# A change to a kernel

A Trainium2 kernel in raw Bass. Each change is traced through the code before it is run; then its result is given, and at the end why.

## The inputs

From the reference program:

~~~python
D_MODEL = 1024
BATCH = 1
SEQ = 1024
DEPTH = 2
DEC_BATCH = 8
DEC_SEQ = 8
PAST_LEN = 8192
PAGE_SIZE = 128
N_EVEN = (DEPTH + 1) // 2
N_ODD = DEPTH // 2
HEAD_DIM = 64
SB_HEADS = 8
SB_WIDTH = SB_HEADS * HEAD_DIM
SB_BLOCK = 128
SSM_WIDTH = D_MODEL // 2
SSM_GROUP = 16
SSM_GROUPS = SSM_WIDTH // SSM_GROUP
SSM_STATE = 64
DIL_PATTERNS = ((128, 1), (512, 4), (2048, 16))
DIL_HEADS = 4
DIL_WIDTH = DIL_HEADS * HEAD_DIM
DIL_BLOCK = 128
ML_HEADS = 4
ML_HEAD_DIM = 128
ML_WIDTH = ML_HEADS * ML_HEAD_DIM
ML_CHUNK = 64
D_FF = 4 * D_MODEL
ROPE_THETA = 10000.0
LN_EPS = 1e-5
DN_ALPHA = (2 * DEPTH) ** 0.25
DN_BETA = (8 * DEPTH) ** -0.25
EVEN_IN = 3 * SB_WIDTH + SSM_WIDTH
EVEN_OUT = SB_WIDTH + SSM_WIDTH
ODD_IN = 3 * len(DIL_PATTERNS) * DIL_WIDTH + 4 * ML_WIDTH + 2 * ML_HEADS
ODD_OUT = DIL_WIDTH + ML_WIDTH
kernel_name = "hybrid_sb_s5_dilated_mlstm_step"
~~~

The reference program's inputs, by name, type and shape:

~~~text
x_prompt: float32 [1, 1024, 1024]
x_sample: float32 [8, 8, 1024]
cache_sb_kv: float32 [1, 640, 128, 2, 8, 64]
state_ssm: float32 [1, 8, 2, 32, 64]
cache_dil0_kv: float32 [1, 8, 128, 2, 4, 64]
cache_dil1_kv: float32 [1, 8, 512, 2, 4, 64]
cache_dil2_kv: float32 [1, 8, 2048, 2, 4, 64]
state_mlstm_c: float32 [1, 8, 4, 128, 128]
state_mlstm_n: float32 [1, 8, 4, 128]
state_mlstm_m: float32 [1, 8, 4]
page_table: int32 [8, 64]
w_in_even: float32 [1, 1024, 2048]
w_out_even: float32 [1, 1024, 1024]
sb_bias: float32 [1, 8]
ssm_lambda_re: float32 [1, 32, 64]
ssm_lambda_im: float32 [1, 32, 64]
ssm_log_dt: float32 [1, 32]
ssm_b_re: float32 [1, 32, 64, 16]
ssm_b_im: float32 [1, 32, 64, 16]
ssm_c_re: float32 [1, 32, 16, 64]
ssm_c_im: float32 [1, 32, 16, 64]
ssm_d: float32 [1, 32, 16]
ssm_w_glu: float32 [1, 512, 512]
w_in_odd: float32 [1, 1024, 4360]
w_out_odd: float32 [1, 768, 1024]
mlstm_b_if: float32 [1, 2, 4]
ln_mix_g: float32 [2, 1024]
ln_mix_b: float32 [2, 1024]
ln_ffn_g: float32 [2, 1024]
ln_ffn_b: float32 [2, 1024]
ffn_w1: float32 [2, 1024, 4096]
ffn_w2: float32 [2, 4096, 1024]
~~~

## The kernel

This version passes the check below. Parts that the changes do not touch are left out, as marked.

~~~python
from contextlib import ExitStack
import numpy as np
import concourse.bass as bass
import concourse.mybir as mybir
F32 = mybir.dt.float32
I32 = mybir.dt.int32
F32R = mybir.dt.float32r
ALU = mybir.AluOpType
ACT = mybir.ActivationFunctionType
AX = mybir.AxisListType
P = 128
SEQ = 1024
DB, DS = 8, 8
NSMP = DB * DS
NT = SEQ + NSMP
D = 1024
KD = D // P
# ... lines 18 to 23 left out
SBH, HD = 8, 64
# ... lines 25 to 31 left out
class Kernel:
# ... lines 33 to 42 left out
    def new_xT(self, name, ctx):
        self.xT_at = next_left(self.nc)
        self.xT = ctx.enter_context(self.nc.sbuf_tensor(name, [P, KD, NT], F32))
    def high_xT(self, name):
        return self.nc.alloc_sbuf_tensor_at(name, [P, KD, NT], F32R, offset=self.xT_at)
    def sem(self, name):
        self.sems.append(self.nc.alloc_semaphore(name))
        return self.sems[-1]
# ... lines 51 to 61 left out
    def __init__(self, K, name, shape, source, side="right", at=None):
        self.K, self.source, self.ctx = K, source, ExitStack()
# ... lines 64 to 79 left out
    def __init__(self, eng, sem, base=0):
        self.eng, self.sem, self.n, self.base = eng, sem, 0, base
# ... lines 82 to 100 left out
def norm_and_turn(K, tag, gain=None, bias=None, outs=None, parts=None, ahead=None, spill=None):
# ... lines 102 to 105 left out
    with ExitStack() as ctx:
        sb = lambda name, shape: ctx.enter_context(nc.sbuf_tensor(f"{tag}_{name}", shape, F32))
# ... lines 108 to 114 left out
        with nc.Block() as block:
# ... lines 116 to 128 left out
            def _(v):
# ... lines 130 to 147 left out
                def copy_out(t):
                    r = rows_of(t)
                    if low is not None:
                        for h in range(2):
                            v.wait_ge(high, 2 * t + h + 1)
                            f, cols = slice(4 * h, 4 * h + 4), slice(t * P, t * P + r)
# ... lines 154 to 218 left out
def project_even(K, T, xH, xL):
# ... lines 220 to 222 left out
    with ExitStack() as ctx:
        sb = lambda name, shape, dt=F32: ctx.enter_context(nc.sbuf_tensor("pe_" + name, shape, dt))
        raw = [sb(f"raw{i}", [P, KD, HALF]) for i in range(2)]
        wH, wL = ([sb(f"{n}{i}", [P, KD, HALF], F32R) for i in range(2)] for n in ("wh", "wl"))
        kn = sb("kn", [P, 2, 512])
# ... lines 228 to 234 left out
        units = []
# ... lines 236 to 335 left out
def stick_prompt(K, T, I, space):
# ... lines 337 to 341 left out
    with ExitStack() as ctx:
        sb = lambda name, shape: ctx.enter_context(nc.sbuf_tensor("sp_" + name, shape, F32))
        zs, l, wT = sb("z", [P, ZS - 4, SEQ]), sb("l", [P, LS, SEQ]), sb("wT", [P, TS, SEQ])
        z = [zs[:, i] for i in range(ZS - 4)] + [K.xT[:, 4 + i, 0:SEQ] for i in range(4)]
        hide, bias, less, none = sb("hide", [P, P]), sb("bias", [P, SBH]), sb("less", [P, SBH]), sb("none", [P, 1])
# ... lines 347 to 510 left out
        self.K = K
        sb = lambda name, shape, dt=F32: ctx.enter_context(K.nc.sbuf_tensor("si_" + name, shape, dt, side="right"))
        self.table = sb("table", [1, DB * NPAGES], I32)
        self.bias, self.mask = sb("bias", [P, 1]), sb("mask", [P, 2, 4, NSMP])
# ... lines 515 to 525 left out
        for c, b, at, src in row_blocks():
# ... lines 527 to 531 left out
        for c, b, at, src in row_blocks():
# ... lines 533 to 546 left out
def stick_sample(K, T, I, factors):
    nc, io = K.nc, K.io
    with ExitStack() as ctx:
        sb = lambda name, shape, dt=F32: ctx.enter_context(nc.sbuf_tensor("ss_" + name, shape, dt))
        more = sb("kv", [P, LOOSE, 4, 2 * HW])
        I.kv += [more[:, i] for i in range(LOOSE)]
        kv, kv_loaded, bias, mask, hmask, sel = I.kv, I.kv_loaded, I.bias, I.mask, I.hmask, I.sel
# ... lines 554 to 785 left out
SG, SC, SS = 32, 16, 64
SJ = SG * SS // P
# ... lines 788 to 794 left out
LC = DS
# ... lines 796 to 801 left out
        self.K = K
        sb = lambda name, shape: ctx.enter_context(K.nc.sbuf_tensor("s5i_" + name, shape, F32, side="right"))
# ... lines 804 to 808 left out
        io, ld = self.K.io, self.loaded
        flat = lambda n: io[n][0].rearrange("g p -> (g p)").rearrange("(j p) -> p j", p=P)
        with self.K.nc.allow_non_contiguous_dma(reason="small"):
# ... lines 812 to 819 left out
class SpaceFactors:
    def __init__(self, K, I, ctx):
        self.K, self.I = K, I
        sb = lambda name, shape: ctx.enter_context(K.nc.sbuf_tensor("s5f_" + name, shape, F32))
# ... lines 824 to 833 left out
        (dt, lrdt, mag, m8, den, rden, am1, t0, t1, t2, gr, gi, th, n_, red, ab, sn, cs_) = self.parts()
# ... lines 835 to 839 left out
        a.activation(m8, lrdt, ACT.Exp, scale=float(LC)).then_inc(self.mag_set, 1)
# ... lines 841 to 845 left out
    def vector(self, v):
        (dt, lrdt, mag, m8, den, rden, am1, t0, t1, t2, gr, gi, th, n_, red, ab, sn, cs_) = self.parts()
# ... lines 848 to 851 left out
        step = Chain(v, own)
# ... lines 853 to 910 left out
        while m < LC:
            er, ei = pw[:, 0, 1:m + 1, :], pw[:, 1, 1:m + 1, :]
# ... lines 913 to 924 left out
        while m < NCH:
            nj = min(SJ, QUARTER * NCH // m)
            for j in range(0, SJ, nj):
                js = slice(j, j + nj)
                er, ei = E[:, 0, js, 0:m], E[:, 1, js, 0:m]
# ... lines 930 to 940 left out
def state_space(K, T, I, F):
# ... lines 942 to 944 left out
    with ExitStack() as ctx:
        sb = lambda name, shape, dt=F32: ctx.enter_context(nc.sbuf_tensor("s5_" + name, shape, dt))
# ... lines 947 to 960 left out
        W = LC * SJ * SC
# ... lines 962 to 964 left out
        G = [g.rearrange("p (r n) -> p r n", r=2) for g in (work[:, 0, 0:2 * QUARTER * NCH],
# ... lines 966 to 974 left out
        with nc.Block() as block:
# ... lines 976 to 1000 left out
            def _(a):
# ... lines 1002 to 1016 left out
                a.activation(h0[:, 1], src[:, 1], ACT.Copy, scale=-1.0).then_inc(S["h0"], 1)
                a.wait_ge(S["h0"], 2)
                a.sem_inc(S["h0"], 1)
# ... lines 1020 to 1035 left out
            def _(v):
# ... lines 1037 to 1046 left out
                for r, (x, y, op, sem) in enumerate(((0, 1, ALU.subtract, S["wr"]), (1, 0, ALU.add, S["wi"]))):
# ... lines 1048 to 1051 left out
                    v.sem_inc(sem, 1)
                def output_weights():
# ... lines 1054 to 1064 left out
                    v.sem_inc(S["ca"], 1)
                quarter = lambda a: a.rearrange("p (j k) -> p j k", j=QUARTER)
                pa, pb = (ring[:, n, :] for n in range(2))
                def forward(q):
                    js = slice(QUARTER * q, QUARTER * (q + 1))
                    er, ei = E[:, 0, js, :], E[:, 1, js, :]
# ... lines 1071 to 1090 left out
                def back(q):
                    js = slice(QUARTER * q, QUARTER * (q + 1))
                    er, ei = E[:, 0, js, :], E[:, 1, js, :]
# ... lines 1094 to 1103 left out
                    v.sem_inc(S["Hn"], 1)
# ... lines 1105 to 1111 left out
                def sample_finals():
# ... lines 1113 to 1124 left out
                    v.sem_inc(S["fin"], 1)
# ... lines 1126 to 1131 left out
                v.sem_inc(S["lastr"], 1)
# ... lines 1133 to 1229 left out
def gate_and_project(K, T, ahead):
    nc, io = K.nc, K.io
    with ExitStack() as ctx:
        sb = lambda name, shape: ctx.enter_context(nc.sbuf_tensor("gp_" + name, shape, F32))
        wg, sq, y = sb("wg", [P, 4, 512]), sb("sq", [P, 4, NT]), sb("y", [P, 4, NT])
        banks = [ctx.enter_context(nc.psum_tensor(f"gp_b{i}", [P, 512], F32)) for i in range(8)]
        ld, cubic, sig, gelu, done, gates, fin = (K.sem("gp_" + n) for n in ("ld", "cub", "sig", "gelu", "done", "gate", "fin"))
        units = [(s, f) for s in range(3) for f in range(4)]
# ... lines 1238 to 1240 left out
        with nc.Block() as block:
# ... lines 1242 to 1269 left out
            def _(a):
                for s in range(3):
                    a.wait_ge(cubic, s + 1)
                    c = sq[:, :, tokens(s)]
                    a.activation(c, c, ACT.Sigmoid, scale=float(GELU_A * GELU_B)).then_inc(sig, 1)
# ... lines 1275 to 1291 left out
def project_and_norm(K, tag, weights, kt, residual, gain, bias, high_part, low, ahead, given=None, high_w=None):
    nc, io = K.nc, K.io
    LAG = 2
    with ExitStack() as ctx:
        sb = lambda name, shape: ctx.enter_context(nc.sbuf_tensor(f"{tag}_{name}", shape, F32))
# ... lines 1297 to 1308 left out
        with nc.Block() as block:
            @block.sync
            def _(sp):
# ... lines 1312 to 1318 left out
                sp.dma_start(gb[:, 1, :], bias.partition_broadcast(P)).then_inc(gb_loaded, 16)
# ... lines 1320 to 1362 left out
            def _(v):
                step = Chain(v, steps)
                def add(t):
# ... lines 1366 to 1372 left out
                    for c in range(2):
                        cols = slice(c * 512, (c + 1) * 512)
# ... lines 1375 to 1378 left out
                        v.bn_stats(stats[0:r, t, c, :], K.x[0:r, t, cols]).then_inc(steps, 1)
# ... lines 1380 to 1394 left out
                def split_low(t):
                    r = rows_of(t)
                    for h in range(2):
                        v.wait_ge(high, 2 * t + h + 1)
                        f, cols = slice(4 * h, 4 * h + 4), slice(t * P, t * P + r)
                        v.tensor_tensor(low[:, f, cols], turn_b[(2 * t + h) % 4][:, :, 0:r], high_part[:, f, cols].bitcast(F32),
                                        ALU.subtract).then_inc(split, 1)
                def low_tile(t):
                    ts = slice(t * P, t * P + rows_of(t))
                    v.wait_ge(x_high, t + 1)
                    v.tensor_tensor(high_part[:, 0:kt, ts], K.xT[:, 0:kt, ts], low[:, 0:kt, ts].bitcast(F32), ALU.subtract).then_inc(x_split, 1)
# ... lines 1406 to 1435 left out
            def _(a):
                def high_tile(t):
                    ts = slice(t * P, t * P + rows_of(t))
                    a.activation(low[:, 0:kt, ts], K.xT[:, 0:kt, ts], ACT.Copy).then_inc(x_high, 1)
# ... lines 1440 to 1446 left out
                for t in range(TT + LAG):
                    if high_w and t + 2 < TT:
                        high_tile(t + 2)
                    if t < TT:
                        r = rows_of(t)
                        a.wait_ge(agg_ready, t + 1)
                        a.activation(std[0:r, t:t + 1], agg[0:r, t, 1:2], ACT.Sqrt, bias=K.eps[0:r, :]).then_inc(std_ready, 1)
# ... lines 1454 to 1467 left out
def feed_forward(K, tag, layer, xH, xL, first_w1, gain, bias, rows, ahead=None):
# ... lines 1469 to 1475 left out
    with ExitStack() as ctx:
        sb = lambda name, shape, dt=F32: ctx.enter_context(nc.sbuf_tensor(f"{tag}_{name}", shape, dt))
# ... lines 1478 to 1514 left out
        first = lambda i, c: isinstance(i, int) and i == 0 and c == 0
        final = lambda i, c: isinstance(i, int) and 2 * i + c == NFC - 1
        with nc.Block() as block:
# ... lines 1518 to 1617 left out
            def _(a):
# ... lines 1619 to 1625 left out
                a.sem_inc(w1_high, 1)
# ... lines 1627 to 1645 left out
                def keep_turned(t):
                    r = rows_of(t)
                    for q in range(2 if t < LATE else 1):
                        n = 2 * t + q
                        a.wait_ge(turned, n + 1)
                        for f in range(4):
                            k = 4 * q + f
                            ins = a.activation(turned_to(t, k), up_b[n % 4][:, f * P:f * P + r], ACT.Identity,
                                               bias=gcol[:, 1, k:k + 1], scale=gcol[:, 0, k:k + 1])
# ... lines 1655 to 1657 left out
                for t in range(TT + LAG):
                    if t < TT:
                        r = rows_of(t)
                        a.wait_ge(agg_ready, t + 1)
                        a.activation(std[0:r, t:t + 1], agg[0:r, t, 1:2], ACT.Sqrt, bias=K.eps[0:r, :]).then_inc(std_ready, 1)
                        if not turn or t >= LATE:
                            a.wait_ge(shift_ready, t + 1)
                            a.activation(K.x[0:r, t, :], K.x[0:r, t, :], ACT.Identity, bias=shift[0:r, t:t + 1],
                                         scale=rstd[0:r, t:t + 1]).then_inc(normed_late if turn else normed, 1)
# ... lines 1667 to 1690 left out
            def _(v):
# ... lines 1692 to 1701 left out
                v.sem_inc(w1_split, 1)
# ... lines 1703 to 1707 left out
                v.sem_inc(added, 4)
# ... lines 1709 to 1742 left out
                def factors(t):
                    r = rows_of(t)
                    v.wait_ge(std_ready, t + 1)
                    v.reciprocal(rstd[0:r, t:t + 1], std[0:r, t:t + 1]).then_inc(steps_done, 1)
# ... lines 1747 to 1764 left out
DILH = 4
# ... lines 1766 to 1772 left out
    step = tile_step(g)
    r, at = t * P // (SEQ // step), t * P % (SEQ // step)
# ... lines 1775 to 1782 left out
        sb = lambda name, shape: ctx.enter_context(nc.sbuf_tensor(tag + name, shape, F32))
# ... lines 1784 to 1788 left out
        ld, qk_done, v_done, products, rotated, v_copied, turned, copied, v_stored, q_kept = (
            K.sem(tag + n) for n in ("ld", "qk", "v", "ab", "rot", "vc", "trn", "cp", "vs", "qkp"))
# ... lines 1791 to 1891 left out
def dilated_both(K, G, g, weights, ahead):
# ... lines 1893 to 1899 left out
    before = [tile_tokens(g - 1, t).start >= tile_step(g - 1) for t in range(NTL)]
    with ExitStack() as ctx:
        sb = lambda name, shape: ctx.enter_context(nc.sbuf_tensor(tag + name, shape, F32))
# ... lines 1903 to 1905 left out
        z, pT = sb("z", [P, 2, DILH, 2 * P]), sb("pT", [P, 2, DILH, 2 * P])
        mask = sb("mask", [P, 2 * P])
# ... lines 1908 to 1912 left out
        ld, qk_done, v_done, products, rotated, v_copied, turned, copied, v_stored, q_kept = (
            K.sem(tag + n) for n in ("ld", "qk", "v", "ab", "rot", "vc", "trn", "cp", "vs", "qkp"))
        mask_ld, logits, z_ready, m_ready, exps, probs, lse_ready, w_turned, pT_ready, out_done, o_copied, l_turned, l_copied, dv, lg = (
            K.sem(tag + n) for n in ("mld", "lgt", "z", "m", "e", "p", "lse", "t", "pT", "o", "oc", "lt", "lc", "dv", "lg"))
# ... lines 1917 to 1932 left out
        with nc.Block() as block:
            @block.sync
            def _(sp):
                sp.dma_start(wv[:, :, :], w_in[:, :, 2 * DW:3 * DW]).then_inc(v_loaded, 16)
                sp.dma_start(rope[:, :, :, :], io["c_rope"][g]).then_inc(ld, 16)
                sp.dma_start(mask[:, :], io["c_bandmask"][0 if g - 1 < 2 else 1]).then_inc(mask_ld, 16)
# ... lines 1939 to 2027 left out
            def _(v):
# ... lines 2029 to 2039 left out
                def centre(u):
# ... lines 2041 to 2050 left out
                    v.sem_inc(m_ready, 1)
                def scale(u):
# ... lines 2053 to 2055 left out
                    v.tensor_tensor(z[:, u % 2, :, lo:], z[:, u % 2, :, lo:],
                                    rl[:, u % 2, :].unsqueeze(2).to_broadcast([P, DILH, 2 * P - lo]), ALU.mult).then_inc(probs, 1)
# ... lines 2058 to 2089 left out
            def _(a):
# ... lines 2091 to 2108 left out
                def keep_weights(u, half):
# ... lines 2110 to 2113 left out
                    a.activation(pT[:, u % 2, 2 * half:2 * half + 2, lo:], pt_b[:, :, lo:], ACT.Copy).then_inc(pT_ready, 1)
# ... lines 2115 to 2136 left out
def last_prompt_and_rows(K, G, weights):
# ... lines 2138 to 2140 left out
    NTL, ZN = SEQ // P, 3
# ... lines 2142 to 2144 left out
    Mrow, cols, wold = G["Mrow"], G["cols"], G["wold"]
    with ExitStack() as ctx:
        sb = lambda name, shape: ctx.enter_context(nc.sbuf_tensor(tag + name, shape, F32))
        ps = lambda name, shape: ctx.enter_context(nc.psum_tensor(f"{tag}ps_{name}", shape, F32))
        z, pT = sb("z", [P, ZN, DILH, 2 * P]), sb("pT", [P, 2, DILH, 2 * P])
        mask = sb("mask", [P, 2 * P])
# ... lines 2151 to 2154 left out
        mask_ld, logits, z_ready, m_ready, exps, probs, lse_ready, w_turned, pT_ready, out_done, o_copied, l_turned, l_copied, own, lg = (
            K.sem(tag + n) for n in ("mld", "lgt", "z", "m", "e", "p", "lse", "t", "pT", "o", "oc", "lt", "lc", "dv", "lg"))
        at = [K.x_at]
# ... lines 2158 to 2163 left out
        gs, before, end_m, ends, one, m_out, wo = (row(n, [MH, NSMP]) for n in ("gs", "bf", "em", "ends", "one", "mo", "wo"))
        R = row("R", [P, NT])
        ld, pe_s, dv, ac, st, zeroed = (K.sem("mr_" + n) for n in ("ld", "pe", "dv", "ac", "st", "zero"))
# ... lines 2167 to 2169 left out
        with nc.Block() as block:
            @block.sync
            def _(sp):
                sp.dma_start(mask[:, :], io["c_bandmask"][1]).then_inc(mask_ld, 16)
# ... lines 2174 to 2177 left out
                with nc.allow_non_contiguous_dma(reason="a few elements"):
                    sp.dma_start(bif[:, :], io["mlstm_b_if"][0].rearrange("a h -> h a"), allow_slow_non_contiguous=True).then_inc(ld, 16)
                    sp.dma_start(before[:, NCK:NE], io["state_mlstm_m"][0].rearrange("b h -> h b"), allow_slow_non_contiguous=True).then_inc(ld, 16)
# ... lines 2181 to 2184 left out
                    sp.dma_start(io["mlstm_m_prompt"][0].rearrange("b h -> h b"), m_out[:, NCK - 1:NCK], allow_slow_non_contiguous=True).then_inc(ld, 16)
                    sp.dma_start(io["mlstm_m_sample"][0].rearrange("b h -> h b"), m_out[:, NCK:NE], allow_slow_non_contiguous=True).then_inc(ld, 16)
# ... lines 2187 to 2251 left out
            def _(v):
                mine, step = Chain(v, own), Chain(v, dv)
                def centre(u):
# ... lines 2255 to 2264 left out
                    v.sem_inc(m_ready, 1)
                def scale(u):
# ... lines 2267 to 2269 left out
                    v.tensor_tensor(z[:, u % ZN, :, lo:], z[:, u % ZN, :, lo:],
                                    rl[:, u % ZN, :].unsqueeze(2).to_broadcast([P, DILH, 2 * P - lo]), ALU.mult).then_inc(probs, 1)
# ... lines 2272 to 2297 left out
                def ends_of_chunks():
# ... lines 2299 to 2302 left out
                    v.sem_inc(st, 1)
# ... lines 2304 to 2337 left out
            def _(a):
                load_exp_and_ln(nc)
                def keep_weights(u, half):
# ... lines 2341 to 2344 left out
                    a.activation(pT[:, u % 2, 2 * half:2 * half + 2, lo:], pt_b[:, :, lo:], ACT.Copy).then_inc(pT_ready, 1)
                def softplus():
                    a.wait_ge(dv, dv_at["capped"])
                    a.activation(l[:, :], l[:, :], ACT.Exp).then_inc(ac, 1)
                    a.wait_ge(ac, 1)
                    a.activation(l[:, :], l[:, :], ACT.Ln, bias=one[:, 0:1]).then_inc(ac, 1)
                def row_exponents():
                    a.wait_ge(dv, dv_at["rows"])
                    a.activation(R[0:MH, :], g_[:, :], ACT.Copy).then_inc(ac, 1)
                    a.activation(R[32:32 + MH, :], x[:, :], ACT.Exp).then_inc(ac, 1)
                    a.activation(R[64:64 + MH, :], l[:, :], ACT.Exp, scale=-1.0).then_inc(ac, 1)
                    a.activation(R[96:96 + MH, :], d0[:, :], ACT.Exp).then_inc(ac, 1)
                    a.activation(wo[:, 0:NE], wo[:, 0:NE], ACT.Exp).then_inc(ac, 1)
# ... lines 2358 to 2384 left out
def dilated_combine(K, tag, oT, lse, cT, slices):
    nc, io = K.nc, K.io
    ntok = cT.shape[2]
    with ExitStack() as ctx:
        sb = lambda name, shape: ctx.enter_context(nc.sbuf_tensor(tag + name, shape, F32))
        mx, sel, t = sb("mx", [DILH, ntok]), sb("sel", [P, 2, P]), sb("t", [P, 512])
        ex, w = [sb(f"e{g}", [DILH, ntok]) for g in range(3)], sb("w", [P, ntok])
        banks = [ctx.enter_context(nc.psum_tensor(f"{tag}b{i}", [P, 512], F32)) for i in range(6)]
        ld, dv, e_, wr, br, us, centred, summed, logs, normed = (
            K.sem(tag + n) for n in ("ld", "dv", "e", "wr", "br", "us", "cen", "sum", "log", "nrm"))
        units = [(pair, n0, nn) for n0, nn in slices for pair in range(2)]
        NS, tokens = len(slices), lambda s: slice(slices[s][0], slices[s][0] + slices[s][1])
        with nc.Block() as block:
# ... lines 2398 to 2402 left out
            def _(v):
# ... lines 2404 to 2410 left out
                def add(s):
# ... lines 2412 to 2414 left out
                    v.tensor_tensor(mx[:, n], mx[:, n], ex[2][:, n], ALU.add).then_inc(summed, 1)
# ... lines 2416 to 2426 left out
                for i, (pair, n0, nn) in enumerate(units):
# ... lines 2428 to 2434 left out
                    v.sem_inc(us, 1)
            @block.scalar
            def _(a):
                load_exp_and_ln(nc)
                for s in range(NS):
                    for g in range(3):
                        a.wait_ge(centred, 3 * s + g + 1)
                        a.activation(ex[g][:, tokens(s)], lse[g][:, tokens(s)], ACT.Exp).then_inc(e_, 1)
# ... lines 2443 to 2445 left out
                for s in range(NS):
                    for g in range(3):
                        a.wait_ge(normed, 3 * s + g + 1)
                        a.activation(w[32 * g:32 * g + DILH, tokens(s)], lse[g][:, tokens(s)], ACT.Exp).then_inc(wr, 1)
# ... lines 2450 to 2460 left out
MH, MD = 4, 128
MW = MH * MD
MC0 = 9 * DW
NCK = SEQ // P
# ... lines 2465 to 2467 left out
def mlstm_project(K, G, first_slab):
    nc, io = K.nc, K.io
    w_in = io["w_in_odd"][0].rearrange("(k p) n -> p k n", p=P)
    mqT, mkT, kn, ve, og = G["mqT"], G["mkT"], G["kn"], G["ve"], G["og"]
# ... lines 2472 to 2474 left out
    units = []
# ... lines 2476 to 2489 left out
    NK = P + NSMP
# ... lines 2491 to 2497 left out
    with ExitStack() as ctx:
        sb = lambda name, shape: ctx.enter_context(nc.sbuf_tensor("mp_" + name, shape, F32))
# ... lines 2500 to 2502 left out
        s_bank = [ctx.enter_context(nc.psum_tensor(f"mp_s{i}", [P, 512], F32)) for i in range(4)]
# ... lines 2504 to 2508 left out
        mask, z = sb("mask", [NSMP, 3, NK]), sb("z", [NSMP, DILH, NK])
# ... lines 2510 to 2514 left out
        pT = [[pT0[:, 0:4], pT0[:, 4:8]], [pT1[0][:, :, :, :], pT1[1][:, :, :, :]], [pT2[:, 0:4], pT2[:, 4:8]]]
# ... lines 2516 to 2522 left out
        n_b = [s_bank[1 + i][0:NSMP, 0:2 * NSMP].rearrange("p (a k) -> p a k", a=2) for i in range(2)]
# ... lines 2524 to 2527 left out
        q_out, mask_ld, mult, red, pv = (K.sem("mp_" + n) for n in ("qo", "mk", "mu", "red", "pv"))
        k_ld, v_ld, q_ld = ([K.sem(f"mp_{n}{i}") for i in range(2)] for n in ("kl", "vl", "ql"))
        raw, centred, exps, scaled, logs, lse_set, turned, l_turned, probs, lse_out, new_out, new_kept, fin, dv = (
            K.sem("mp_" + n) for n in ("raw", "cen", "exp", "scl", "log", "lse", "trn", "ltr", "prb", "lo", "no", "nk", "fin", "dv"))
        cleared, rows_ld, zeroed, masked, gathered = (K.sem("mp_" + n) for n in ("clr", "rld", "zero", "msk", "gat"))
        with nc.Block() as block:
            @block.sync
            def _(sp):
# ... lines 2536 to 2545 left out
                for g in groups:
                    sp.dma_start(scratch[g], G["qs"][g][:, :]).then_inc(q_out, 16)
                    sp.dma_start(mask[:, g, :], io["c_dmask"][g]).then_inc(mask_ld, 16)
# ... lines 2549 to 2559 left out
            def _(p):
                p.memset(ve[:, :, :, MD:MD + 1], 1.0).then_inc(ones, 1)
                p.wait_ge(ones, 1)
                for half in range(2):
                    p.memset(pT[1][half].rearrange("p b c r -> p (b c r)"), 0.0).then_inc(zeroed, 1)
# ... lines 2565 to 2578 left out
            def _(pe):
                def unit(i):
# ... lines 2581 to 2592 left out
                    elif n is not None:
                        for k in range(KD):
                            at = (f % 2) * P
                            mm = pe.matmul(b[:, 0:n[1]], slab[s % 2][:, k, at:at + P], K.xT[:, k, n[0]:n[0] + n[1]],
                                           start=(k == 0), stop=(k == KD - 1))
                    else:
                        r = rows_of(f)
                        for k in range(KD):
                            mm = pe.matmul(b[0:r, 0:MSLAB], K.xT[:, k, f * P:f * P + r], slab[s % 2][:, k, :],
                                           start=(k == 0), stop=(k == KD - 1))
                    mm.then_inc(done, 1)
                def scores(g):
                    qk = G["qks"][g]
                    if g >= 1:
                        pe.wait_ge(lse_out, g)
                        pe.wait_ge(masked, g)
                        pe.wait_ge(probs, g)
                    for h in range(DILH):
                        lo = HD * (h % 2)
                        pe.matmul(n_b[h % 2][:, h // 2, :], qk[lo:lo + HD, h // 2, :], qk[lo:lo + HD, 2 + h // 2, :], start=True, stop=True)
# ... lines 2613 to 2633 left out
                def values(g, pair):
# ... lines 2635 to 2637 left out
                    for c in range(C):
                        for n in (first, first + 1):
                            b = n % DB
                            lo = QUAD * (b % 4)
                            mm = pe.matmul(o_b[lo:lo + QUAD, b // 4, :], pT[g][b // 4][:, b % 4, c, :], vc[:, n % 2, c * DW:(c + 1) * DW],
                                           start=(c == 0), stop=(c == C - 1), skip_group_check=True)
                    mm.then_inc(pv, 1)
                def collect(g):
                    pe.wait_ge(masked, g + 1)
# ... lines 2647 to 2655 left out
                for i in range(len(units)):
# ... lines 2657 to 2668 left out
            def _(a):
                load_exp_and_ln(nc)
                def copy(i):
                    s, kind, f, n = units[i]
# ... lines 2673 to 2678 left out
                    elif kind == "v":
                        a.activation(ve[0:r, f, 2 * half:2 * half + 2, 0:MD], b[0:r, 0:MSLAB].rearrange("p (h d) -> p h d", h=2),
                                     ACT.Copy).then_inc(copied, 1)
                    elif kind == "kn":
                        a.activation(kn[0:r, f, :], b[0:r, :], ACT.Copy, scale=MD ** -0.5).then_inc(copied, 1)
                    else:
                        a.activation(og[0:r, f, MSLAB * half:MSLAB * (half + 1)], b[0:r, 0:MSLAB], ACT.Sigmoid).then_inc(copied, 1)
# ... lines 2686 to 2688 left out
                def exponents(g):
                    a.wait_ge(centred, g + 1)
                    for h in range(DILH):
                        ins = a.activation(z[:, h, :], z[:, h, :], ACT.Exp, accum_out=l[:, h:h + 1])
# ... lines 2693 to 2695 left out
                def keep_probabilities(g):
# ... lines 2697 to 2701 left out
                    for h in range(DILH):
                        for half in range(2):
                            src = pT_b[:, slot(h), QUAD * half:QUAD * (half + 1)].rearrange("p (b i) -> p b i", b=4)
                            if C == 1:
                                a.activation(pT[g][half][:, :, 0, DS * h:DS * (h + 1)], src, ACT.Copy)
                            else:
                                dst = pT[g][half].rearrange("p b c r -> p b (c r)")
# ... lines 2709 to 2728 left out
                for i in range(len(units)):
# ... lines 2730 to 2732 left out
                    s = units[i][0]
# ... lines 2734 to 2744 left out
            def _(v):
                step = Chain(v, dv)
                v.memset(gather[:, :], 0.0).then_inc(cleared, 1)
                v.wait_ge(mask_ld, 16 * 3)
                wide = lambda x, n: x.unsqueeze(2).to_broadcast([NSMP, DILH, n])
# ... lines 2750 to 2754 left out
                def centre(g):
# ... lines 2756 to 2758 left out
                    for half in range(2):
                        step(v.scalar_tensor_tensor(z[:, 2 * half:2 * half + 2, P:NK], n_b[half], HD ** -0.5,
                                                    mask[:, g, P:NK].unsqueeze(1).to_broadcast([NSMP, 2, NSMP]), ALU.mult, ALU.add))
                    step(v.scalar_tensor_tensor(z[:, :, 0:P], c_b, HD ** -0.5, mask[:, g, 0:P].unsqueeze(1).to_broadcast([NSMP, DILH, P]),
# ... lines 2763 to 2765 left out
                def scale(g):
                    v.wait_ge(exps, g + 1)
                    step(v.reciprocal(rl[:, :], l[:, :]))
# ... lines 2769 to 2775 left out
                def mask_heads(g):
# ... lines 2777 to 2781 left out
                    v.tensor_tensor(om[:, :, :], o_b, hm[:, :].unsqueeze(1).to_broadcast([P, 2, DW]), ALU.mult).then_inc(masked, 1)
# ... lines 2783 to 2786 left out
                for w in range(4):
                    for b in range(DB):
# ... lines 2789 to 2795 left out
                        if w >= 1 and b == 2:
                            scale(w - 1)
                        if w >= 1 and b == 3:
                            log_sum(w - 1)
                        if n < NKV:
                            reduce(n)
                mask_heads(2)
                finish(2)
def mlstm_prompt(K, G):
    nc, io = K.nc, K.io
    mqT, mkT, kn, ve, og, Mrow, cols, wold = (G[n] for n in ("mqT", "mkT", "kn", "ve", "og", "Mrow", "cols", "wold"))
    units = [(c, h) for c in range(NCK) for h in range(MH)]
    NU = len(units)
    W = MD + 1
    with ExitStack() as ctx:
        sb = lambda name, shape: ctx.enter_context(nc.sbuf_tensor("mc_" + name, shape, F32))
        CT, mask, Mall = sb("CT", [P, MH, W]), sb("mask", [P, P]), sb("Mall", [P, NCK, MH, P])
        e, pT, kw, hg = (sb(n, [P, 2, P]) for n in ("e", "pT", "kw", "hg"))
        nm, den = sb("nm", [P, 2, W]), sb("den", [P, 2, 2])
        cs, ns = sb("cs", [P, MH, P]), sb("ns", [MH, P])
        s_b = [ctx.enter_context(nc.psum_tensor(f"mc_s{i}", [P, 2, P], F32)) for i in range(2)]
        n_b = [ctx.enter_context(nc.psum_tensor(f"mc_n{i}", [P, 2, W], F32)) for i in range(2)]
        u_b = [ctx.enter_context(nc.psum_tensor(f"mc_u{i}", [P, W], F32)) for i in range(2)]
# ... lines 2819 to 2824 stand in the diff
            def _(sp):
                sp.dma_start(mask[:, :], io["c_mlmask"]).then_inc(ld, 16)
                for c in range(NCK):
                    sp.dma_start(Mall[:, c], G["Mrow_kept"][:, c * P:(c + 1) * P].partition_broadcast(P)).then_inc(m_ld[c], 16)
                sp.wait_ge(fin, 2)
                sp.dma_start(io["mlstm_c_prompt"][0, 0].rearrange("h v k -> v h k"), cs[:, :, :]).then_inc(sto, 16)
                sp.dma_start(io["mlstm_n_prompt"][0, 0], ns[:, :]).then_inc(sto, 16)
                sp.wait_ge(sto, 32)
            @block.tensor
            def _(pe):
                def scores(u):
                    c, h = units[u]
                    t = slice(c * P, (c + 1) * P)
                    if u >= 2:
                        pe.wait_ge(pr, u - 1)
                    pe.matmul(s_b[u % 2][:, 0, :], mkT[:, h, t], mqT[:, h, t], start=True, stop=True).then_inc(sc, 1)
                def values(u):
                    c, h = units[u]
                    t = slice(c * P, (c + 1) * P)
                    if u >= 2:
                        pe.wait_ge(er, u - 1)
# ... lines 2846 to 2848 left out
                    pe.matmul(n_b[u % 2][:, 1, :], mqT[:, h, t], CT[:, h, :], start=True, stop=True)
                    pe.wait_ge(pr, u + 1)
                    pe.matmul(n_b[u % 2][:, 0, :], pT[:, u % 2, :], ve[:, c, h, :], start=True, stop=True).then_inc(nd, 1)
                    pe.wait_ge(kwr, u + 1)
                    if u >= 2:
                        pe.wait_ge(cu, u - 1)
                    pe.matmul(u_b[u % 2][:, :], kw[:, u % 2, :], ve[:, c, h, :], start=True, stop=True).then_inc(ud, 1)
                def turn(u):
                    pe.wait_ge(hr, u + 1)
                    if u >= 2:
                        pe.wait_ge(hc, u - 1)
                    pe.transpose(h_b[u % 2][:, :], hg[:, u % 2, :], K.ident[:, :]).then_inc(ht, 1)
                for s in range(NU + 3):
                    if s < NU:
                        scores(s)
                    if 1 <= s <= NU:
                        values(s - 1)
                    if s >= 3:
                        turn(s - 3)
                pe.wait_ge(cu, NU)
                pe.wait_ge(hc, NU)
                for h in range(MH):
                    b = s_b[h % 2]
                    mm = pe.transpose(b[:, h // 2, :], CT[:, h, 0:MD], K.ident[:, :])
                mm.then_inc(c_done, 1)
# ... lines 2874 to 2896 stand in the diff
                    if u >= 2:
                        v.wait_ge(nd, u - 1)
                    v.scalar_tensor_tensor(pT[:, u % 2, :], s_b[u % 2][:, 0, :], MD ** -0.5, e[:, u % 2, :], ALU.mult, ALU.mult).then_inc(pr, 1)
                def outputs(u):
# ... lines 2901 to 2907 stand in the diff
                    v.wait_ge(c0, 1)
                    v.scalar_tensor_tensor(CT[:, h, :], CT[:, h, :], wold[:, h, c:c + 1], u_b[u % 2][:, :], ALU.mult, ALU.add).then_inc(cu, 1)
                    d, f = den[:, u % 2, 0:1], den[:, u % 2, 1:2]
                    step(v.scalar_tensor_tensor(d, n[:, MD:W], -1.0, n[:, MD:W], ALU.mult, ALU.max))
                    step(v.tensor_tensor(d, d, cols[:, c, 2, h:h + 1], ALU.max))
                    step(v.reciprocal(f, d))
                    if u >= 2:
# ... lines 2915 to 2922 stand in the diff
                        weights(s)
                v.wait_ge(c_done, 2)
                for q in range(2):
                    step(v.tensor_copy(cs[:, q::2, :], s_b[q][:, :, :]))
                v.sem_inc(fin, 1)
                v.tensor_copy(ns[:, :], h_b[0][0:MH, :]).then_inc(fin, 1)
            @block.scalar
            def _(a):
# ... lines 2931 to 2941 stand in the diff
                        a.wait_ge(ht, u + 1)
                        a.activation(K.xT[:, 2 + h, c * P:(c + 1) * P], h_b[u % 2][:, :], ACT.Copy).then_inc(hc, 1)
def mlstm_sample(K, G, ahead):
    nc, io = K.nc, K.io
    mqT, mkT, kn, ve, og, Mrow, cols, wold = (G[n] for n in ("mqT", "mkT", "kn", "ve", "og", "Mrow", "cols", "wold"))
    W, L = MD + 1, TT - 1
    with ExitStack() as ctx:
        sb = lambda name, shape: ctx.enter_context(nc.sbuf_tensor("ms_" + name, shape, F32))
        craw, CT, cs = sb("craw", [P, 2, DB, P]), sb("CT", [P, 2, DB, W]), sb("cs", [P, 2, DB, P])
        nraw, nT, nTo, ns = sb("nraw", [DB * MH, P]), sb("nT", [P, DB, MH]), sb("nTo", [P, DB, MH]), sb("ns", [DB * MH, P])
        selh, mask, bmask = sb("selh", [MH, MH, P]), sb("mask", [NSMP, NSMP]), sb("bmask", [NSMP, DB])
        qm, kwm, wsm = sb("qm", [P, DB, NSMP]), sb("kwm", [NSMP, DB, P]), sb("wsm", [NSMP, DB])
        e, pT, hg, nm, den = sb("e", [NSMP, NSMP]), sb("pT", [NSMP, NSMP]), sb("hg", [NSMP, P]), sb("nm", [NSMP, W]), sb("den", [NSMP, 2])
        t_b = [ctx.enter_context(nc.psum_tensor(f"ms_t{i}", [P, 4, P], F32)) for i in range(2)]
        s_b = ctx.enter_context(nc.psum_tensor("ms_s", [NSMP, 2, NSMP], F32))
        n_b = ctx.enter_context(nc.psum_tensor("ms_n", [NSMP, 2, W], F32))
        u_b = [ctx.enter_context(nc.psum_tensor(f"ms_u{i}", [P, 3, W], F32)) for i in range(3)]
        h_b = ctx.enter_context(nc.psum_tensor("ms_h", [P, P], F32))
        ld, tin, cin, sc, ms_, ex, pr, nd, ur, hr, ht, hc, pre, dv, to, co, sto, nin, kr, pd = (
            K.sem("ms_" + n) for n in ("ld", "tin", "cin", "sc", "ms", "ex", "pr", "nd", "ur", "hr", "ht", "hc", "pre", "dv",
                                       "to", "co", "sto", "nin", "kr", "pd"))
        qz, wsr, nTr, nk, nTd = (K.sem("ms_" + n) for n in ("qz", "wsr", "nTr", "nk", "nTd"))
        cl, st = [K.sem("ms_cl0"), K.sem("ms_cl1")], [K.sem("ms_st0"), K.sem("ms_st1")]
        GROUPS = [(0, 3), (3, 6), (6, 8)]
        with nc.Block() as block:
            @block.sync
            def _(sp):
                sp.dma_start(nraw[:, :], io["state_mlstm_n"][0].rearrange("b h k -> (b h) k")).then_inc(ld, 16)
                sp.dma_start(selh[:, :, :], io["c_selh"]).then_inc(ld, 16)
                sp.dma_start(mask[:, :], io["c_mlmask_s"]).then_inc(ld, 16)
# ... lines 2972 to 2988 left out
            def _(pe):
                pe.wait_ge(ld, 64)
                pe.transpose(h_b[:, 0:DB * MH], nraw[:, :], K.ident[0:DB * MH, 0:DB * MH]).then_inc(nin, 1)
                for h in range(MH):
# ... lines 2993 to 2999 left out
                    if h >= 1:
                        pe.wait_ge(pr, h)
# ... lines 3002 to 3005 left out
                    if h >= 1:
                        pe.wait_ge(hr, h)
                    for b in range(DB):
                        pe.matmul(n_b[:, 1, :], qm[:, b, :], CT[:, h % 2, b, :], start=(b == 0), stop=(b == DB - 1))
                    pe.wait_ge(pr, h + 1)
                    pe.matmul(n_b[:, 0, :], pT[:, :], ve[0:NSMP, L, h, :], start=True, stop=True).then_inc(nd, 1)
# ... lines 3012 to 3014 left out
                    for b in range(DB):
                        mm = pe.matmul(u_b[b // 3][:, b % 3, :], kwm[:, b, :], ve[0:NSMP, L, h, :], start=True, stop=True)
                    mm.then_inc(pd, 1)
                    pe.wait_ge(hr, h + 1)
# ... lines 3019 to 3022 left out
                    pe.transpose(h_b[:, 0:NSMP], hg[:, :], K.ident[0:NSMP, 0:NSMP]).then_inc(ht, 1)
                    pe.wait_ge(ur, 3 * h + 3)
                    for q in range(2):
                        for b in range(4):
                            mm = pe.transpose(t_b[q][:, b, :], CT[:, h % 2, 4 * q + b, 0:MD], K.ident[:, :])
# ... lines 3028 to 3032 left out
            def _(p):
# ... lines 3034 to 3036 left out
                for h in range(MH):
                    if h >= 1:
                        p.wait_ge(nd, h)
# ... lines 3040 to 3044 left out
                    p.tensor_tensor(wsm[:, :], bmask[:, :], cols[0:NSMP, L, 3, h:h + 1].to_broadcast([NSMP, DB]), ALU.mult).then_inc(wsr, 1)
                    p.wait_ge(wsr, h + 1)
                    p.tensor_tensor(kwm[:, :, :], kn[0:NSMP, L, h * MD:(h + 1) * MD].unsqueeze(1).to_broadcast([NSMP, DB, P]),
                                    wsm[:, :].unsqueeze(2).to_broadcast([NSMP, DB, P]), ALU.mult).then_inc(kr, 1)
            @block.scalar
            def _(a):
# ... lines 3051 to 3053 left out
                for h in range(MH):
# ... lines 3055 to 3057 left out
                    for q in range(2):
                        a.wait_ge(tin, 2 * h + q + 1)
                        a.activation(CT[:, h % 2, 4 * q:4 * q + 4, 0:MD], t_b[q][:, :, :], ACT.Copy).then_inc(cin, 1)
                    a.activation(CT[:, h % 2, :, MD:W], nT[:, :, h:h + 1], ACT.Copy).then_inc(cin, 1)
                    a.wait_ge(ms_, h + 1)
                    a.activation(e[:, :], e[:, :], ACT.Exp, bias=cols[0:NSMP, L, 0, h:h + 1], scale=-1.0).then_inc(ex, 1)
                    a.wait_ge(ht, h + 1)
                    a.activation(K.xT[:, 2 + h, SEQ:NT], h_b[:, 0:NSMP], ACT.Copy).then_inc(hc, 1)
                    if h >= 2:
                        a.wait_ge(st[h % 2], 16 * (h // 2))
                    for q in range(2):
                        a.wait_ge(to, 2 * h + q + 1)
                        a.activation(cs[:, h % 2, 4 * q:4 * q + 4, :], t_b[q][:, :, :], ACT.Copy).then_inc(co, 1)
                a.wait_ge(nin, 2)
                a.activation(ns[:, :], h_b[0:DB * MH, :], ACT.Copy).then_inc(sto, 1)
            @block.vector
            def _(v):
                step = Chain(v, dv)
                v.wait_ge(ld, 64)
                for h in range(MH):
                    v.wait_ge(sc, h + 1)
                    v.tensor_tensor(e[:, :], s_b[:, 1, :], mask[:, :], ALU.add).then_inc(ms_, 1)
                    v.wait_ge(ex, h + 1)
                    if h >= 1:
                        v.wait_ge(nd, h)
                    v.scalar_tensor_tensor(pT[:, :], s_b[:, 0, :], MD ** -0.5, e[:, :], ALU.mult, ALU.mult).then_inc(pr, 1)
                    v.wait_ge(nd, h + 1)
                    step(v.tensor_scalar(nm[:, :], n_b[:, 1, :], cols[0:NSMP, L, 1, h:h + 1], None, ALU.mult))
                    step(v.tensor_tensor(nm[:, :], nm[:, :], n_b[:, 0, :], ALU.add))
                    d, f = den[:, 0:1], den[:, 1:2]
                    step(v.scalar_tensor_tensor(d, nm[:, MD:W], -1.0, nm[:, MD:W], ALU.mult, ALU.max))
                    step(v.tensor_tensor(d, d, cols[0:NSMP, L, 2, h:h + 1], ALU.max))
                    step(v.reciprocal(f, d))
                    if h >= 1:
                        v.wait_ge(ht, h)
                    v.scalar_tensor_tensor(hg[:, :], nm[:, 0:MD], f, og[0:NSMP, L, h * MD:(h + 1) * MD], ALU.mult, ALU.mult).then_inc(hr, 1)
                    c = CT[:, h % 2, :, :]
                    step(v.tensor_tensor(c, c, wold[:, h, NCK:NE].unsqueeze(2).to_broadcast([P, DB, W]), ALU.mult))
                    v.wait_ge(pd, h + 1)
                    for i, (b0, b1) in enumerate(GROUPS):
                        v.tensor_tensor(CT[:, h % 2, b0:b1, :], CT[:, h % 2, b0:b1, :], u_b[i][:, 0:b1 - b0, :], ALU.add).then_inc(ur, 1)
                    v.wait_ge(ur, 3 * h + 3)
                    v.tensor_copy(nTo[:, :, h:h + 1], CT[:, h % 2, :, MD:W]).then_inc(nk, 1)
                v.wait_ge(nk, MH)
                v.sem_inc(nTd, 1)
def program(nc, io):
    with ExitStack() as ctx:
        K = Kernel(nc, io, ctx)
        with ExitStack() as even:
            uT = even.enter_context(nc.sbuf_tensor("uT", [P, 4, NT], F32, side="right"))
            uT_at = nc._sbuf_addr_for_side("right")
            space = SpaceInputs(K, even)
            sample = even.enter_context(ExitStack())
# ... lines 3111 to 3142 left out
            with nc.sbuf_tensor("po0_wh1", [P, 4, D], F32R) as second:
# ... lines 3144 to 3153 left out
        G = {}
# ... lines 3155 to 3160 left out
        G["Mrow"], G["cols"], G["wold"] = (kept.enter_context(nc.sbuf_tensor(n, shape, F32)) for n, shape in (
            ("Mrow", [MH, NT]), ("cols", [P, TT, 4, MH]), ("wold", [P, MH, NE])))
        G["Mrow_kept"] = nc.dram_tensor("Mrow_kept", (MH, SEQ), F32, kind="Internal").ap()
        with ExitStack() as dil:
# ... lines 3165 to 3179 left out
            G["cT"] = odd.enter_context(nc.sbuf_tensor("cT", [P, 2, NT], F32, side="right"))
# ... lines 3181 to 3183 left out
            dilated_combine(K, "dc_", G["oT"], G["lseT"], G["cT"][:, :, 0:SEQ], [(0, 512), (512, 512)])
        with ExitStack() as ml:
# ... lines 3186 to 3188 left out
            G["ve"] = sb("ve", [P, TT, MH, MD + 1])
            G["kn_at"] = next_left(nc)
            G["kn"] = sb("kn", [P, TT, MW])
            G["og_at"] = next_left(nc)
            G["og"] = sb("og", [P, TT, MW])
# ... lines 3194 to 3196 left out
            dilated_combine(K, "dd_", G["oTs"], G["lseTs"], G["cT"][:, :, SEQ:NT], [(0, NSMP)])
# ... lines 3198 to 3229 left out
def group_weights(K, g, at=None):
# ... lines 3231 to 3247 left out
def constants():
# ... lines 3249 to 3261 left out
    for g, (_, dil) in enumerate(WINDOWS):
        step = tile_step(g)
# ... lines 3264 to 3310 left out
~~~

## The check

Each version is built for the chip and then run in the instruction-level simulator with its race detector on. The run must end, and the outputs must be finite and agree with the reference within bounds. A version can fail by a data race, a semaphore race, a deadlock, NaN or inf, wrong values, a read of memory that it has not written, or a refusal by the build. The simulator fills memory that was never written with NaN and refuses most reads of bytes that still belong to an earlier tile. The race detector takes semaphore waits and drains, with what follows from them, as order. Queue order serves between TensorE's matmuls and transposes, except in the row-tile case below; on another engine it does not order a compute instruction's write after an earlier compute instruction's read, whatever the distance. It also counts as data races, when nothing orders them, two engines on one PSUM bank and 32-partition quadrant, reads included; two matmuls from different row tiles of one tiling mode into one bank and quadrant; and two Pool instructions in which different Q7 cores both read or both write the same 16 partitions, the cores being counted from each operand's start partition. A wait on an engine's compute instruction covers its earlier compute instructions. Most reads of SBUF or PSUM bytes last written under another tensor's name are refused, padding included.

## Change 1, to the kernel above

~~~diff
--- before.py
+++ after.py
@@ -2819,6 +2819,7 @@
         h_b = [ctx.enter_context(nc.psum_tensor(f"mc_h{i}", [P, P], F32)) for i in range(2)]
         ld, sc, ex, er, pr, nd, hr, ht, hc, kwr, ud, cu, dv, fin, c_done, sto, c0 = (
             K.sem("mc_" + n) for n in ("ld", "sc", "ex", "er", "pr", "nd", "hr", "ht", "hc", "kw", "ud", "cu", "dv", "fin", "cd", "sto", "c0"))
+        n_scaled = K.sem("mc_nsc")
         masked, dil_kept, m_ld = K.sem("mc_masked"), K.sem("mc_dk"), [K.sem(f"mc_m{c}") for c in range(NCK)]
         with nc.Block() as block:
             @block.sync
@@ -2874,23 +2875,24 @@
                 pe.transpose(h_b[0][0:MH, :], CT[:, :, MD:W].rearrange("p a b -> p (a b)"), K.ident[:, :]).then_inc(c_done, 1)
             @block.gpsimd
             def _(p):
+                p.wait_ge(ld, 16)
+                def add_mask(c):
+                    p.wait_ge(m_ld[c], 16)
+                    p.tensor_tensor(Mall[:, c], Mall[:, c], mask[:, :].unsqueeze(1).to_broadcast([P, MH, P]), ALU.add).then_inc(masked, 1)
+                add_mask(0)
+                for u, (c, h) in enumerate(units):
+                    if u >= 2:
+                        p.wait_ge(ud, u - 1)
+                    p.tensor_scalar(kw[:, u % 2, :], kn[:, c, h * MD:(h + 1) * MD], cols[:, c, 3, h:h + 1], None, ALU.mult).then_inc(kwr, 1)
+                    if h == 1 and c + 1 < NCK:
+                        add_mask(c + 1)
                 p.tensor_copy(K.xT[:, 0:2, :], G["cT"][:, :, :]).then_inc(dil_kept, 1)
                 p.wait_ge(dil_kept, 1)
+                p.wait_ge(masked, NCK)
             @block.vector
             def _(v):
                 step = Chain(v, dv)
                 v.memset(CT[:, :, :].rearrange("p a b -> p (a b)"), 0.0).then_inc(c0, 1)
-                v.wait_ge(ld, 16)
-                def mask_exponents(u):
-                    c, h = units[u]
-                    if h == 0:
-                        v.wait_ge(m_ld[c], 16)
-                    if u >= 2:
-                        v.wait_ge(pr, u - 1)
-                    v.tensor_tensor(e[:, u % 2, :], Mall[:, c, h, :], mask[:, :], ALU.add).then_inc(dv, 1)
-                    step.n += 1
-                    v.wait_ge(dv, step.n)
-                    v.sem_inc(masked, 1)
                 def weights(u):
                     v.wait_ge(ex, u + 1)
                     v.wait_ge(sc, u + 1)
@@ -2901,7 +2903,7 @@
                     c, h = units[u]
                     n = nm[:, u % 2, :]
                     v.wait_ge(nd, u + 1)
-                    step(v.tensor_scalar(n, n_b[u % 2][:, 1, :], cols[:, c, 1, h:h + 1], None, ALU.mult))
+                    v.wait_ge(n_scaled, u + 1)
                     v.tensor_tensor(n, n, n_b[u % 2][:, 0, :], ALU.add).then_inc(er, 1)
                     v.wait_ge(er, u + 1)
                     v.wait_ge(ud, u + 1)
@@ -2915,8 +2917,6 @@
                         v.wait_ge(ht, u - 1)
                     v.scalar_tensor_tensor(hg[:, u % 2, :], n[:, 0:MD], f, og[:, c, h * MD:(h + 1) * MD], ALU.mult, ALU.mult).then_inc(hr, 1)
                 for s in range(NU + 2):
-                    if s < NU:
-                        mask_exponents(s)
                     if s >= 2:
                         outputs(s - 2)
                     if s < NU:
@@ -2931,11 +2931,17 @@
                 for s in range(NU + 3):
                     if s < NU:
                         c, h = units[s]
-                        a.wait_ge(masked, s + 1)
-                        a.activation(e[:, s % 2, :], e[:, s % 2, :], ACT.Exp, bias=cols[:, c, 0, h:h + 1], scale=-1.0).then_inc(ex, 1)
+                        a.wait_ge(masked, c + 1)
                         if s >= 2:
-                            a.wait_ge(ud, s - 1)
-                        a.activation(kw[:, s % 2, :], kn[:, c, h * MD:(h + 1) * MD], ACT.Copy, scale=cols[:, c, 3, h:h + 1]).then_inc(kwr, 1)
+                            a.wait_ge(pr, s - 1)
+                        a.activation(e[:, s % 2, :], Mall[:, c, h, :], ACT.Exp, bias=cols[:, c, 0, h:h + 1], scale=-1.0).then_inc(ex, 1)
+                    if 1 <= s <= NU:
+                        u = s - 1
+                        c, h = units[u]
+                        a.wait_ge(nd, u + 1)
+                        if u >= 2:
+                            a.wait_ge(hr, u - 1)
+                        a.activation(nm[:, u % 2, :], n_b[u % 2][:, 1, :], ACT.Copy, scale=cols[:, c, 1, h:h + 1]).then_inc(n_scaled, 1)
                     if s >= 3:
                         u = s - 3
                         c, h = units[u]
~~~

### Trace

1. The diff, in order.
 - Semaphores: `n_scaled` ("mc_nsc") is new.
 - gpsimd: waits `ld`; `add_mask(c)` adds `mask` into `Mall[:, c]` in place and increments `masked` once per chunk. It also takes over the `kw` multiply (`kwr`), moves the `K.xT[:, 0:2, :]` copy to the end, and adds a closing wait on `masked` at `NCK`.
 - vector: loses `mask_exponents`, with its `ld`, `m_ld[c]`, `pr` and `dv` waits and its `masked` increment.
 - vector `outputs`: the scaling of `n_b[u % 2][:, 1, :]` becomes a wait on `n_scaled`.
 - vector loop: the call to `mask_exponents(s)` goes.
 - scalar: `Exp` now reads `Mall[:, c, h, :]` and writes `e[:, s % 2, :]`, after `masked >= c+1` and `pr >= s-1`. The `kw` copy goes. A scaled copy from `n_b` to `nm` increments `n_scaled`.

2. Mask and exponents. Does `Exp` read `Mall` before it is loaded and masked? `add_mask(c)` waits `m_ld[c] >= 16`, each a semaphore with one DMA, after `ld >= 16` for `mask`. It increments `masked` to c+1. At s=0 scalar waits `masked >= 1`; at s=17, c=4, it waits 5; at s=31, c=7, it waits 8. NCK is 8, and gpsimd adds chunks 0, then 1 to 7 at h==1, so 8 increments are reached. Shapes are [P, 4, 128] on all three operands. All are SBUF fp32, so the GPSIMD ban on PSUM is not touched. Only gpsimd increments `masked` now.

3. Buffer `e`. Unit s overwrites slot s % 2, last read by `weights(s-2)`. That instruction raises `pr` to s-1, and scalar waits for `pr >= s-1` from s=2. The first two slots are written by scalar before `weights` waits `ex >= u+1`. Nothing reads `e` unwritten, and the old same-slot write is ordered through the same `pr`.

4. `kw` on gpsimd. Unit u writes slot u % 2; the previous reader is the `u_b` matmul of u-2, which brings `ud` to u-1. The code waits `ud >= u - 1` for u>=2: unit 2 waits 1, unit 17 waits 16, unit 31 waits 30. PE waits `kwr >= u+1`, with one increment per unit. `kn` and `cols` were read in this block by other engines with no in-block producer wait, and the change brings no new writer. The `tensor_scalar` takes a [P, 1] fp32 scalar from SBUF and writes SBUF.

5. Pool core overlap. GPSIMD instructions do not form a barrier between cores, as the Trainium skill's GPSIMD reference warns. Do different cores meet on a partition? `Mall`, `mask`, `kw`, `kn`, `cols`, `K.xT` and `cT` operands all start at partition 0 and span 128, so each core stays on its own 16 partitions. No gpsimd instruction reads what another core wrote.

6. The moved `K.xT[:, 0:2, :]` copy. Scalar writes `K.xT[:, 2 + h, ...]`, planes 2 to 5, disjoint from 0 and 1. The copy formerly started the block with nothing holding other engines behind it, and it still completes under `p.wait_ge(dil_kept, 1)` before gpsimd leaves the block. Running later creates no new pair of unordered accesses.

7. `n_b` and its banks. PE writes half 1, then half 0 with `nd`. Scalar waits `nd >= u+1`, reads half 1 and increments `n_scaled`. Could vector read the same bank and quadrants at once? Vector waits `n_scaled >= u + 1` before the add that reads half 0, so the two readers are serial. Could PE overwrite under scalar's read? `values(u+2)` waits `er >= u+1`; `er` comes from the add, which follows `n_scaled`. The bank is released only after both reads. The PSUM page counts reads against reads as collisions, and this pair is ordered. The other slot was already written by PE while vector read this one, so the two tensors lie in separate banks.

8. `nm`. Scalar writes all W=129 columns, the same shape as the `n_b` half. Slot reuse at unit u needs `outputs(u-2)` finished: its last reader is the `hg` instruction, `hr` = u-1, and scalar waits `hr >= u - 1`. At u=2 that is 1; at u=31 it is 30. The `n[:, MD:W]` reads come before that instruction in vector's stream and are covered. The in-place add reads scalar's value after `n_scaled` and is followed by `er >= u+1`. `Copy` with a [P, 1] `scale` is the form the removed `kw` line used, with a PSUM source that ScalarE may read.

9. Waits lost on vector. The removed `dv` wait also covered earlier vector instructions. `den[:, u % 2]` is rewritten at u after being read by `hg(u-2)`. What orders it now? `outputs(u)` waits `n_scaled >= u+1`, behind which scalar waited `hr >= u-1`; its own `er >= u+1` wait covers earlier vector work too. `CT[:, h, :]`, written four units before, is behind that same `er` wait. The `pT` overwrite waits `nd >= u-1`, which is unchanged. `hg` keeps the `ht` wait. `Chain` counts its own calls, and the removed block added exactly one `dv` increment with one `step.n`, so the remaining targets agree. Vector no longer touches `mask` or `Mall`, so its lost `ld` and `m_ld` waits have no consumer.

10. Deadlock question, by hand. s=0: scalar does Exp(0); PE scores(0); vector weights(0), `pr`=1. s=1: Exp(1) precedes the `nd >= 1` wait; PE runs scores(1), values(0) with `pr >= 1`, and raises `nd` to 1; scalar scales unit 0. Vector weights(1) needs only `ex >= 2`. s=2: Exp(2) needs `pr >= 1`; scalar then needs `nd >= 2`, hence `pr >= 2`, already given by weights(1). Vector outputs(0) needs `n_scaled >= 1` and `ud >= 1`, given by gpsimd's unconditioned kw(0).

11. A middle trip, s=17. Exp(17) needs `pr >= 16`. Scaling unit 16 needs `nd >= 17`: weights(16), whose Exp(16) was one trip earlier, and `er >= 15` from outputs(14). It also needs `hr >= 15`, again outputs(14), run by vector before weights(16). That needs n_scaled 15, from scalar trip 15, and `ht >= 13`, turn(12), from PE trip 15. Scalar's final part waits `ht >= 15`, turn(14), after PE's values(16): its `kwr >= 17` needs gpsimd past `ud >= 15`, and `cu >= 15` needs outputs(14). No edge returns to scalar trip 17 or later.

12. Chunk edge and tail. add_mask(4) follows kw(13), which needs `ud >= 12`; Exp(16) needs it later, so no cycle. At s=32 scalar scales unit 31 with `nd >= 32`, and vector's outputs(31) follows at its s=33. Trips 33 and 34 only turn. PE's final transposes wait `cu` and `hc` at NU as before.

13. Left-out lines 2846 to 2848 hold PE's wait for `CT`; the diff does not alter them, and the first matmul there precedes any wait on `pr`, so no removed vector wait stood in for them. One more semaphore is allocated; the lines that manage them are left out, so its limit is not decided here.

14. Weighing: no fault stands. The riskiest new access is scalar's read of `n_b[u % 2][:, 1, :]` beside vector's and PE's use of that bank; `v.wait_ge(n_scaled, u + 1)` and PE's `er` wait close it. The slot reuse of `nm` is closed by `a.wait_ge(hr, u - 1)`. The forecast is a pass.

Verdict before the run: it passes the check (chance of passing: 90 in 100).

### Result

The version passed the check. It also gave the right result on a Trainium2 chip.

## Why change 1 passed

A near version was refused by the build:

~~~text
AssertionError: scalar_tensor_tensor: in0 and in1 cannot both be in PSUM; an instruction reads at most one non-scalar input from PSUM (copy one to SBUF first)
  line 3186, in program: mlstm_prompt(K, G)
  line 2885, in mlstm_prompt: @block.vector
  line 2911, in _: outputs(s - 2)
  line 2899, in outputs: v.scalar_tensor_tensor(n, n_b[u % 2][:, 1, :], cols[:, c, 1, h:h + 1], n_b[u % 2][:, 0, :], ALU.mult, ALU.add).then_inc(er, 1)
~~~

From that version to this one (the hunks that bear on the fault; 3 others are left out):

~~~diff
--- before.py
+++ after.py
@@ -2820,4 +2820,5 @@
         ld, sc, ex, er, pr, nd, hr, ht, hc, kwr, ud, cu, dv, fin, c_done, sto, c0 = (
             K.sem("mc_" + n) for n in ("ld", "sc", "ex", "er", "pr", "nd", "hr", "ht", "hc", "kw", "ud", "cu", "dv", "fin", "cd", "sto", "c0"))
+        n_scaled = K.sem("mc_nsc")
         masked, dil_kept, m_ld = K.sem("mc_masked"), K.sem("mc_dk"), [K.sem(f"mc_m{c}") for c in range(NCK)]
         with nc.Block() as block:
@@ -2897,14 +2904,17 @@
                     n = nm[:, u % 2, :]
                     v.wait_ge(nd, u + 1)
-                    v.scalar_tensor_tensor(n, n_b[u % 2][:, 1, :], cols[:, c, 1, h:h + 1], n_b[u % 2][:, 0, :], ALU.mult, ALU.add).then_inc(er, 1)
+                    v.wait_ge(n_scaled, u + 1)
+                    v.tensor_tensor(n, n, n_b[u % 2][:, 0, :], ALU.add).then_inc(er, 1)
                     v.wait_ge(er, u + 1)
                     v.wait_ge(ud, u + 1)
                     v.wait_ge(c0, 1)
                     v.scalar_tensor_tensor(CT[:, h, :], CT[:, h, :], wold[:, h, c:c + 1], u_b[u % 2][:, :], ALU.mult, ALU.add).then_inc(cu, 1)
-                    d = den[:, u % 2, :]
-                    step(v.tensor_scalar(d, n[:, MD:W], cols[:, c, 2, h:h + 1], None, ALU.abs_max))
+                    d, f = den[:, u % 2, 0:1], den[:, u % 2, 1:2]
+                    step(v.scalar_tensor_tensor(d, n[:, MD:W], -1.0, n[:, MD:W], ALU.mult, ALU.max))
+                    step(v.tensor_tensor(d, d, cols[:, c, 2, h:h + 1], ALU.max))
+                    step(v.reciprocal(f, d))
                     if u >= 2:
                         v.wait_ge(ht, u - 1)
-                    v.scalar_tensor_tensor(hg[:, u % 2, :], n[:, 0:MD], d, og[:, c, h * MD:(h + 1) * MD], ALU.divide, ALU.mult).then_inc(hr, 1)
+                    v.scalar_tensor_tensor(hg[:, u % 2, :], n[:, 0:MD], f, og[:, c, h * MD:(h + 1) * MD], ALU.mult, ALU.mult).then_inc(hr, 1)
                 for s in range(NU + 2):
                     if s >= 2:
@@ -2926,7 +2936,11 @@
                             a.wait_ge(pr, s - 1)
                         a.activation(e[:, s % 2, :], Mall[:, c, h, :], ACT.Exp, bias=cols[:, c, 0, h:h + 1], scale=-1.0).then_inc(ex, 1)
-                        if s >= 2:
-                            a.wait_ge(ud, s - 1)
-                        a.activation(kw[:, s % 2, :], kn[:, c, h * MD:(h + 1) * MD], ACT.Copy, scale=cols[:, c, 3, h:h + 1]).then_inc(kwr, 1)
+                    if 1 <= s <= NU:
+                        u = s - 1
+                        c, h = units[u]
+                        a.wait_ge(nd, u + 1)
+                        if u >= 2:
+                            a.wait_ge(hr, u - 1)
+                        a.activation(nm[:, u % 2, :], n_b[u % 2][:, 1, :], ACT.Copy, scale=cols[:, c, 1, h:h + 1]).then_inc(n_scaled, 1)
                     if s >= 3:
                         u = s - 3
@@ -3075,9 +3089,13 @@
                     v.scalar_tensor_tensor(pT[:, :], s_b[:, 0, :], MD ** -0.5, e[:, :], ALU.mult, ALU.mult).then_inc(pr, 1)
                     v.wait_ge(nd, h + 1)
-                    step(v.scalar_tensor_tensor(nm[:, :], n_b[:, 1, :], cols[0:NSMP, L, 1, h:h + 1], n_b[:, 0, :], ALU.mult, ALU.add))
-                    step(v.tensor_scalar(den[:, :], nm[:, MD:W], cols[0:NSMP, L, 2, h:h + 1], None, ALU.abs_max))
+                    step(v.tensor_scalar(nm[:, :], n_b[:, 1, :], cols[0:NSMP, L, 1, h:h + 1], None, ALU.mult))
+                    step(v.tensor_tensor(nm[:, :], nm[:, :], n_b[:, 0, :], ALU.add))
+                    d, f = den[:, 0:1], den[:, 1:2]
+                    step(v.scalar_tensor_tensor(d, nm[:, MD:W], -1.0, nm[:, MD:W], ALU.mult, ALU.max))
+                    step(v.tensor_tensor(d, d, cols[0:NSMP, L, 2, h:h + 1], ALU.max))
+                    step(v.reciprocal(f, d))
                     if h >= 1:
                         v.wait_ge(ht, h)
-                    v.scalar_tensor_tensor(hg[:, :], nm[:, 0:MD], den[:, :], og[0:NSMP, L, h * MD:(h + 1) * MD], ALU.divide, ALU.mult).then_inc(hr, 1)
+                    v.scalar_tensor_tensor(hg[:, :], nm[:, 0:MD], f, og[0:NSMP, L, h * MD:(h + 1) * MD], ALU.mult, ALU.mult).then_inc(hr, 1)
                     c = CT[:, h % 2, :, :]
                     step(v.tensor_tensor(c, c, wold[:, h, NCK:NE].unsqueeze(2).to_broadcast([P, DB, W]), ALU.mult))
~~~

The easiest place to break was the scaling and summing of the two halves of `n_b`. ScalarE reads one half from PSUM and writes SBUF: `a.activation(nm[:, u % 2, :], n_b[u % 2][:, 1, :], ACT.Copy, scale=...)`. VectorE then runs `v.tensor_tensor(n, n, n_b[u % 2][:, 0, :], ALU.add)`, where `n` is a slice of `nm` in SBUF, so only one tensor input is in PSUM.

The near version fused both steps into one `scalar_tensor_tensor` with `n_b[u % 2][:, 1, :]` and `n_b[u % 2][:, 0, :]` as inputs. The message states the rule: an instruction reads at most one non-scalar input from PSUM. The Trainium skill's PSUM page states it for VectorE: given two, the chip reads the second as zeros, without an error.

The split needs order, since two engines now read one bank. `v.wait_ge(n_scaled, u + 1)` puts the add after the ScalarE read. PE's `pe.wait_ge(er, u - 1)` holds the next write of the slot behind both reads. `a.wait_ge(hr, u - 1)` keeps ScalarE from overwriting `nm` before the `hg` instruction has read it.

The near version's fused line in `mlstm_sample` breaks the same rule and is likely refused too (not run). This version has it split there as well.

The trace in hindsight. The forecast was right. Steps 7 and 8 decided it: the two `n_b` readers are serial, and the `nm` slot waits on `hr`. Steps 10 to 12 closed the deadlock question, and recounting gives the same values, such as `ud >= 15` for unit 16 and `hr >= 15` for scaling unit 16.

One detail of step 10 is false: `weights(1)` needs `sc >= 2` as well as `ex >= 2`. PE raises it in `scores(1)`, which has no `pr` wait and runs before `values(0)`, so the conclusion stands. In the same step kw(0) has no `ud` wait, but it does follow gpsimd's waits on `ld` and `m_ld[0]`, which only DMAs raise. The trace checked ScalarE's PSUM source but did not count the PSUM inputs of VectorE's add, the rule the near version broke; the add has one.

Step 7 inferred separate banks for the `n_b` pair. Step 13 rested on left-out lines for PE's wait on `CT` and for the semaphore limit. The pass settles these doubts for this build and simulator run, and the chip run gave the right result.

To carry over. When a VectorE step on matmul results is moved or fused, count its tensor inputs in PSUM (at most one). When the step is split across two engines, check a wait between the two readers of the bank and one before each reused slot.
